# A change to a kernel

A Trainium2 kernel in raw Bass. Each change is traced through the code before it is run; then its result is given, and at the end why.

## The inputs

From the reference program:

~~~python
D_MODEL = 2048
BATCH = 1
SEQ = 256
DEPTH = 1
POOL_WIDTH = 1024
POOL_GROUPS = 4
POOL_WINDOWS = (2, 4, 8, 16)
POOL_GROUP_DIM = POOL_WIDTH // POOL_GROUPS
CONF_WIDTH = 1024
CONF_KERNEL = 31
SCONV_WIDTH = 1024
SCONV_KERNEL = 3
N_BRANCH = 3
OFF_POOL = POOL_WIDTH
OFF_CONF = OFF_POOL + 2 * CONF_WIDTH
OFF_SCONV = OFF_CONF + 3 * SCONV_WIDTH
D_IN = OFF_SCONV + N_BRANCH * D_MODEL
D_FF = 5504
FFN_KERNEL = 3
EPS = 1e-6
DEPTH_2 = 2
GRID_W = 64
CTX_LEN = 256
HD = 64
H_A = 8
D_A = H_A * HD
H_B = 12
HKV_B = 4
D_B = H_B * HD
KV_B = HKV_B * HD
H_C = 6
NOPE_C = 128
ROPE_DIM = 64
QK_C = NOPE_C + ROPE_DIM
V_C = 128
D_C = H_C * V_C
Q_LORA = 768
KV_LORA = 512
D_MIX = D_A + D_B + D_C
N_IN = 3 * D_A + D_B + 2 * KV_B + Q_LORA + KV_LORA + ROPE_DIM + D_MIX
NA_ROWS = 8
NA_COLS = 16
SW_WINDOW = 128
SW_BLOCK = 128
Q_BLOCK = 128
ROPE_BASE = 10000.0
ADA_SCALE = 0.5
NEG_INF = -1e30
_drawn_inputs = setup_inputs
def setup_inputs(seed=0):
    out = dict(first_inputs(seed))
    for name, value in second_inputs(seed + 1).items():
        if name != "x":
            out[name + "_2"] = value
    return out
def setup_inputs(seed=0):
    import zlib
    import numpy as np
    out = dict(_drawn_inputs(seed))
    spreads = {}
    factors = {'gate_b': 8.0,
     'pool_scale': 2.673,
     'conf_conv_b': 4.894,
     'conf_ln_g': 3.374,
     'conf_ln_b': 8.0,
     'ctx_2': 3.242,
     'norm_w_2': 8.0,
     'b_ada_2': 8.0,
     'qn_a_2': 8.0,
     'kn_a_2': 8.0,
     'rpb_a_2': 8.0,
     'qn_b_2': 8.0,
     'kn_b_2': 8.0,
     'sink_b_2': 8.0,
     'qa_norm_2': 8.0,
     'kva_norm_2': 8.0,
     'w_qb_2': 4.386,
     'qn_c_2': 8.0,
     'kn_c_2': 8.0}
    for name, (base, spread) in spreads.items():
        noise = np.random.default_rng([zlib.crc32(name.encode()), seed]).standard_normal(out[name].shape)
        drawn = base * np.exp(spread * noise) if base else spread * noise
        out[name] = __import__('jax').numpy.asarray(drawn.astype(out[name].dtype))
    for name, factor in factors.items():
        out[name] = (out[name] * factor).astype(out[name].dtype)
    return out
~~~

## The kernel

This version passes the check below. Parts that the changes do not touch are left out, as marked.

~~~python
from contextlib import ExitStack
import numpy as np
import concourse.bass as bass
from concourse import mybir
F32 = mybir.dt.float32
F32R = mybir.dt.float32r
ALU = mybir.AluOpType
ACT = mybir.ActivationFunctionType
AX_X = mybir.AxisListType.X
P = 128
D = 2048
S = 256
KD = D // P
EPS = 1e-6
SLOTS = 8
HI_SLOTS = 4
QW = 8 * P
BANKS = 4
# ... lines 19 to 25 left out
KB = BR // P
# ... lines 27 to 32 left out
FF_CH = D_FF // P
FF_GROUP = 8
FF_GROUPS = FF_CH // FF_GROUP
FF_REST = FF_CH - FF_GROUPS * FF_GROUP
# ... lines 37 to 49 left out
MOD_FFN = [0, 2, 2, 0, 2, 2, 2, 0, 2, 2, 0, 2, 2, 2, 0, 2] + [0] * LATE + [2, 0] * 5 + [0] * 3
assert len(MOD_FFN) == 2 * FF_GROUP + KD and sum(MOD_FFN) == 32
def weave(quarters, mods, before=0, lags=(0, 1, 2)):
    out, pos, cpos, a, n = [], 0, 0, 0, len(quarters)
# ... lines 54 to 73 left out
FFN_WEAVE = weave([2] * 2 * FF_GROUP + [1] * KD, MOD_FFN, lags=(0, 2, 3))
REST_WEAVE = weave([2] * 2 * FF_REST + [1] * KD, [0] * (2 * FF_REST + KD))
# ... lines 76 to 83 left out
FFN_BLOCKS = sum(MOD_FFN) // 8
# ... lines 85 to 97 left out
Q0, T0 = {}, {}
_q = _t = 0
for _name, _nq, _nt in PHASES:
    Q0[_name], T0[_name] = _q, _t
    _q, _t = _q + _nq, _t + _nt
NQ = _q
def _banks():
    banks, free, last = [], [], {}
    for name, _, nt in PHASES:
        for t in range(nt):
            ts = len(banks)
# ... lines 109 to 115 left out
BANK, FREE = _banks()
# ... lines 117 to 127 left out
        elif name in ("z0", "z1"):
# ... lines 129 to 134 left out
SQ = _converted()
# ... lines 136 to 165 left out
def repeat(eng, count, body, peel=0):
    n = count - peel
    if n > 1:
        with eng.Fori(0, n) as i:
            body(i)
    elif n == 1:
        body(0)
    for i in range(n, count):
        body(i)
# ... lines 175 to 178 left out
def build(nc, stream, xT, ctxT, params, consts, natten, out):
    resid = nc.dram_tensor("resid_dram", (P, KD * 2 * S), F32, kind="Internal").ap()
    KIB = 1024
# ... lines 182 to 202 left out
    hcat = sb("hcat", [KD, 4 * S], F32R, "hcat")
    thirdcat = sb("thirdcat", [KB, 2 * S], F32R, "q")
# ... lines 205 to 232 left out
    hfull = sb("hfull", [2, 2, S], F32, "q", 28 * KIB)
    ln_sum = sb("ln_sum", [2, S], F32, "q", 20 * KIB)
    up = sb("up", [S], F32, "work", 6 * KIB)
# ... lines 236 to 238 left out
    tmp = sb("tmp", [2, 2 * S], F32, "work", 12 * KIB)
# ... lines 240 to 256 left out
    with ExitStack() as ctx:
        psum = ctx.enter_context(nc.psum_tensor("psum", [P, 8, 512], F32))
        def sem(name):
            return ctx.enter_context(nc.semaphore(name))
        raw_in = [sem(f"raw_in{i}") for i in range(SLOTS)]
        hi_ready = sem("hi_ready")
        lo_ready = sem("lo_ready")
        weights_used = sem("weights_used")
        psum_free = sem("psum_free")
# ... lines 266 to 326 left out
        ycat_hi = sem("ycat_hi")
        ycat_lo = sem("ycat_lo")
        spilled = sem("spilled")
        half_done = sem("half_done")
        resid_in = [sem(f"resid_in{i}") for i in range(2)]
        out_done = sem("out_done")
        x_tile = sem("x_tile")
# ... lines 334 to 339 stand in the diff
        h_lo = sem("h_lo")
        ones = cv("ones")
        halves = cv("halves")
        jobs = []
        src_no = cat_no = pair_no = 0
        def job(name, srcs, n, width, scale=(), cat=(), after=None, roped=False, eps=EPS, at_=None, pairs=None):
            nonlocal src_no, cat_no, pair_no
# ... lines 347 to 354 left out
        JOBS_OF = {}
# ... lines 356 to 359 left out
        def rst_of(j, p0=0, p1=P):
            w = jobs[j]["width"]
            if jobs[j]["at"]:
                return jobs[j]["at"][1][p0:p1]
            return cq_rst[p0:p1, 0:w] if jobs[j]["name"] == "cq" else rst[p0:p1, j % 2, 0:w]
# ... lines 365 to 373 left out
        group("norm2", lambda: running("norm2", racc[:, 0, 0:S], 0, rst[:, 0, 0:S]))
        group("hc0", lambda: running("hc0", racc[:, 0, S:2 * S], S, rst[:, 0, S:2 * S], (0, 1)))
# ... lines 376 to 511 left out
        def pair_of(l, kind, c, qt):
            q0 = P * qt
# ... lines 514 to 524 left out
            elif kind == "b":
                t = c // 3
                u.update(qk=[[(qkv[r, c, q0:q0 + P], qkv[r, 6 + t, k0:k0 + nk]) for r in halves_]], v=[P * t, P * t + HD],
                         nv=HD, y=X[:, 4 + c, q0:q0 + P], sink=H_B * l + B_ORDER[2 * c])
# ... lines 529 to 531 left out
            else:
                u.update(qk=[[(cqk[:, 2 * c + a, q0:q0 + P], cqk[:, KN + 2 * c + a, k0:k0 + nk]) for a in range(2)],
                             [(cqk[r, QROPE + c, q0:q0 + P], cqk[r, KR + c, k0:k0 + nk]) for r in halves_]],
                         v=[P * (2 * c), P * (2 * c + 1)], nv=P, y=X[:, 10 + 2 * c:12 + 2 * c, q0:q0 + P])
# ... lines 536 to 550 left out
            z0 = sum(Z_SPLIT[l][:"ab".index(kind) + 1])
            for s, p in at.items():
                assert p < 2 or pairs[PAIRS_OF[f"{kind}{l}"][p - 2]]["c"] + (0 if kind == "a" else 4) < z0 + (s - 2) // 4
            return at
        PIECE = {"pooled": 0, "sconv": 8, "acc": 16, "ffn": 32}
        XT = {"wo": 0, "ffn": KD, "out0": 2 * KD, "out1": 3 * KD + 1}
        RS = {"ln": 0, "wo": KB, "ctx": KB + KD, "ffn": KB + 2 * KD, "out0": KB + 3 * KD}
# ... lines 558 to 563 stand in the diff
        @block.sync
        def _(sp):
            def x_piece(i):
                n = KD // X_PIECES
                sp.dma_start(X[:, n * i:n * i + n, 0:S], xT[:, n * i:n * i + n, :]).then_inc(x_in[i], 16)
            def first(n):
                sp.wait_ge(weights_used, n + 1)
# ... lines 571 to 573 left out
            first(0)
            x_piece(1)
            first(1)
# ... lines 577 to 579 left out
            for n in range(2, 5):
                first(n)
            sp.dma_start(par[:, KD:], params[:, KD:]).then_inc(params_in, 16)
            first(5)
            sp.dma_start(con[:, 2 * P:], consts[:, 2 * P:CO["invcount"]]).then_inc(consts_in, 16)
            sp.dma_start(invcount[:, :], consts[:, CO["invcount"]:]).then_inc(consts_in, 16)
            first(6)
            first(7)
            def load(n0, i):
                for k in range(SLOTS):
                    n = n0 + SLOTS * i + k
                    sp.wait_ge(weights_used, n + 1)
# ... lines 592 to 594 left out
            n = SLOTS
            while n < NQ:
                turns = 0
                while n % SLOTS == 0 and n + SLOTS * (turns + 1) <= NQ and \
                        not any(n + SLOTS * turns + k in CHUNKS for k in range(SLOTS)):
# ... lines 600 to 603 left out
                else:
                    sp.wait_ge(weights_used, n + 1)
                    w = used(n, 0)
                    sp.dma_start(raw[:, n % SLOTS, 0:w], stream[n][:, 0:w]).then_inc(raw_in[n % SLOTS], 16)
# ... lines 608 to 614 left out
        def _(act):
            def hi(c, d=0):
# ... lines 617 to 620 left out
                act.wait_ge(raw_in[slot], 16 * (s // SLOTS + 1) + 16 // SLOTS * d)
                act.wait_ge(weights_used, (SQ[c - HI_SLOTS] + SLOTS if c >= HI_SLOTS else HI_SLOTS + c) + d + 1)
                n = used(s, d)
                act.activation(whi[:, c % HI_SLOTS, 0:n], raw[:, slot, 0:n], ACT.Copy).then_inc(hi_ready, 1)
# ... lines 625 to 659 left out
            def piece(n, nb, cat, k, c0):
                act.wait_ge(piece_ready, n + nb + 1)
                act.activation(pick(cat, k, c0, c0 + S), tmp[:, n % 2, 0:S], ACT.Copy).then_inc(piece_hi, 1)
            def of_tile(func, dst, bank, s, d, no, nb, bias=0.0, width=S, scale=1.0):
                act.wait_ge(weights_used, s + d + SLOTS + 1)
# ... lines 665 to 671 left out
            def pair(j, m):
# ... lines 673 to 681 left out
                act.activation(hcat[:, 2 * m:2 * m + 2, S * c:S * c + S], hfull[:, n % 2, :, :],
                               ACT.Copy).then_inc(h_hi, 1)
# ... lines 684 to 701 left out
            def conf(i):
                for k in range(8):
                    if not (isinstance(i, int) and k + AHEAD < FRONT):
                        hi(C0["conf"] + k + AHEAD, 8 * i)
                    if k % 2 == 1:
                        act.wait_ge(h1_tmp, 4 * i + (k // 2 + 1))
                        act.activation(pick(hcat, 4 * i + k // 2, 0, S), tmp[:, k // 2 % 2, 0:S],
                                       ACT.Copy).then_inc(h1_hi, 1)
# ... lines 710 to 717 left out
            for k in range(16):
                hi(C0["pool"] + k + AHEAD)
                if k % 2 == 1:
                    t = k // 2
                    act.wait_ge(weights_used, Q0["pool"] + k + SLOTS + 1)
                    if t >= 2:
                        act.wait_ge(piece_ready, PIECE["pooled"] + t - 1)
                    act.activation(pool_input(t)[:, PADW:], psum[:, (T0["pool"] + t) % BANKS, 0:S],
                                   ACT.Copy).then_inc(pool_copied, 1)
                    act.drain().then_inc(psum_free, 1)
# ... lines 728 to 742 left out
            for k in range(2):
                hi(C0["mix"] + k + AHEAD)
                act.wait_ge(weights_used, Q0["mix"] + k + SLOTS + 1)
# ... lines 746 to 769 left out
            def ln_at(t):
# ... lines 771 to 776 left out
                elif t == 8:
                    root(JOBS_OF["ln"][0])
                elif t in (10, 11):
# ... lines 780 to 782 left out
                elif t in (12, 13):
                    for k in four:
                        act.wait_ge(ln_ready, KB + k + 1)
                        act.activation(thirdcat[:, k, 0:S], conv[:, k, :], ACT.Copy).then_inc(ln_act, 1)
# ... lines 787 to 789 left out
            def y_hi(l, g):
# ... lines 791 to 795 left out
                act.activation(hcat[:, at:at + b - a, 0:chunks_w(l)], X[:, a:b, 0:chunks_w(l)], ACT.Copy).then_inc(ycat_hi, 1)
# ... lines 797 to 801 left out
            def wo(i):
                for k in range(8):
                    hi(C0["wo"] + k + AHEAD, 8 * i)
                    if k % 2 == 1:
                        t, d = k // 2, 4 * i
                        act.wait_ge(x_tile, XT["wo"] + t + d + 1)
                        act.wait_ge(rsq_used, RS["wo"] + t + d + 1)
                        act.activation(pick(hcat, 4 * i + t, 0, S), pick(X, 4 * i + t, 0, S), ACT.Identity,
# ... lines 810 to 817 stand in the diff
                        no = SIG["ffn"] + c + cb
                        act.wait_ge(gate_ready, c + cb + d + 1)
                        act.wait_ge(sig_used, no + d + 1)
                        act.activation(sig[:, no % 2, :], half[:, c % 2, :], ACT.Sigmoid).then_inc(sig_ready, 1)
                    elif 0 < t <= 2 * n:
                        piece(PIECE["ffn"] + c + cb, d, thirdcat, c, 0)
                    if e["nq"] == 2:
                        hi(c0 + e["cpos"] + 1 + AHEAD, FFN_Q * g)
                    if at_:
                        at_(t)
            def rest_extra(t):
                if t == 0:
                    root(JOBS_OF["norm2"][0])
                if t >= 2 * FF_REST:
                    k = t - 2 * FF_REST
# ... lines 833 to 835 left out
            def ctx_extra(t):
                m = t - 2 * FF_GROUP
                if t == 1:
                    root(JOBS_OF["hc0"][0])
                if m >= 0 and m % 2 == 1:
                    pair(JOBS_OF["hc0"][0], m // 2)
            def finished(k):
                act.wait_ge(x_tile, XT["ffn"] + k + 1)
                act.wait_ge(rsq_used, RS["ffn"] + k + 1)
                square(RS["ffn"] + k, k % 2, 0, [lambda: X[:, k, 0:S]] * 2, [fin_gain[:, k:k + 1], 1.0])
            def last_extra(t):
                if t == 0:
                    act.wait_ge(vector_stage, STAGE["silu_c"])
                    act.activation(fin_gain[:, :], fin_gain[:, :], ACT.Sqrt)
# ... lines 850 to 859 stand in the diff
                first = T0[f"{name}{l}"]
                for u, (s, nq) in enumerate(t[0:2] for t in tiles_):
                    hi(SQ.index(s) + AHEAD)
                    if name == "a" and l and Z_PAIRS + u < KD // 2:
                        pair(JOBS_OF["hc1"][0], Z_PAIRS + u)
                    for_heads(items[u], first, l)
                    if nq == 2:
                        hi(SQ.index(s) + 1 + AHEAD)
                return items[len(tiles_):]
            def for_heads(todo, first, l):
                for it in sorted(todo, key=lambda it: it[0] not in ("sq", "csq")):
                    if it[0] == "fin":
                        root(it[1])
                    elif it[0] == "csq":
# ... lines 874 to 877 left out
                        if C["psum"]:
                            act.wait_ge(weights_used, tiles_of_c[l][C["tile"]][0] + SLOTS + 1)
                        else:
                            act.wait_ge(psum_free, copied(first, C["tile"]))
# ... lines 882 to 884 left out
                    elif it[0] in ("kfin", "qfin"):
                        col_root(l, it[1] + (3 if it[0] == "qfin" else 0))
                    elif it[0] == "vt":
                        n = it[1]
                        act.wait_ge(vt_ready, n + 1)
                        act.activation(vtok[:, :, vts[n][1]:vts[n][1] + P],
                                       psum[:, 7, :].rearrange("p (t c) -> p t c", t=4),
                                       ACT.Copy).then_inc(vt_used, 1)
                    elif it[0] == "cat" and it[2] < len(jobs[it[1]]["cat"]):
                        cat_hi_part(jobs[it[1]], it[2])
                    elif it[0] == "sq":
                        act.wait_ge(psum_free, copied(first, it[4]))
# ... lines 897 to 914 left out
            def transposed(no):
# ... lines 916 to 919 left out
                act.activation(probsT[:, :, 0:nk], psum[:, T_BANK:T_BANK + 2, 0:nk], ACT.Copy).then_inc(pt_ready, 1)
# ... lines 921 to 993 left out
        def _(vec):
# ... lines 995 to 998 left out
            def lo(c, d=0, dc=None):
# ... lines 1000 to 1003 left out
                vec.wait_ge(hi_ready, c + (d if dc is None else dc) + 1)
                n = used(s, d)
                vec.tensor_tensor(wlo[:, slot, 0:n], raw[:, slot, 0:n], whi[:, c % HI_SLOTS, 0:n].bitcast(F32),
                                  ALU.subtract).then_inc(lo_ready, 1)
            def tile_done(s, d):
                vec.wait_ge(weights_used, s + d + SLOTS + 1)
# ... lines 1010 to 1022 left out
            def deviation(j):
# ... lines 1024 to 1026 left out
                vec.tensor_scalar(r, sum_of(j), 1.0 / J["n"], J["eps"], ALU.mult,
                                  ALU.add).then_inc(stat_ready, 1)
# ... lines 1029 to 1054 left out
            def pair(j, m, between=None):
# ... lines 1056 to 1064 left out
                if m:
                    vec.wait_ge(h_hi, n + 2)
                    vec.tensor_tensor(hcat[:, 2 * m - 2:2 * m, 2 * S + S * c:3 * S + S * c], hfull[:, (n - 1) % 2, :, :],
                                      hcat[:, 2 * m - 2:2 * m, S * c:S * c + S].bitcast(F32),
                                      ALU.subtract).then_inc(h_lo, 1)
# ... lines 1070 to 1078 left out
            vec.sem_inc(psum_free, BANKS)
# ... lines 1080 to 1083 left out
            for i in range(X_PIECES):
                n = KD // X_PIECES
                for k in range(n * i, n * i + n):
                    vec.wait_ge(xg_hi, k + 1)
                    vec.scalar_tensor_tensor(hcat[:, k, 3 * S:4 * S], X[:, k, 0:S], pv("norm1_g", k),
                                             hcat[:, k, S:2 * S].bitcast(F32), ALU.mult, ALU.subtract).then_inc(xg_lo, 1)
# ... lines 1090 to 1097 left out
            def conf(i):
                for k in range(8):
                    s, d = Q0["conf"] + k, 8 * i
                    ps = psum[:, (T0["conf"] + k // 2) % BANKS, 0:S]
                    if k % 2 == 1:
                        kk = 4 * i + k // 2
                        vec.wait_ge(h1_hi, 4 * i + (k // 2 + 1))
                        vec.tensor_tensor(pick(hcat, kk, 2 * S, 3 * S), tmp[:, k // 2 % 2, 0:S],
                                          pick(hcat, kk, 0, S).bitcast(F32), ALU.subtract).then_inc(h1_lo, 1)
# ... lines 1107 to 1111 left out
                    elif k % 4 == 1:
                        tile_done(s, d)
                        vec.tensor_tensor(half[:, 1, :], ps, rst_of(norm1), ALU.mult).then_inc(psum_free, 1)
                    else:
                        tile_done(s, d)
                        vec.tensor_tensor(half[:, 0, :], ps, rst_of(norm1), ALU.mult).then_inc(psum_free, 1)
# ... lines 1118 to 1137 left out
            def piece_low(n, cat, k, c0, loff):
                vec.wait_ge(piece_hi, n + 1)
                vec.tensor_tensor(cat[:, k, c0 + loff:c0 + loff + S], tmp[:, n % 2, 0:S], cat[:, k, c0:c0 + S].bitcast(F32),
                                  ALU.subtract).then_inc(piece_lo, 1)
# ... lines 1142 to 1167 left out
            def sconv(i):
                for k in range(24):
# ... lines 1170 to 1177 left out
                    if k % 6 == 3:
# ... lines 1179 to 1181 left out
                        vec.tensor_tensor(half[:, 0, :], psum[:, bank, 0:S], sig[:, no % 2, :],
                                          ALU.mult).then_inc(psum_free, 2)
# ... lines 1184 to 1190 left out
                    if k % 6 == 5:
# ... lines 1192 to 1194 left out
                        vec.tensor_tensor(tmp[:, n % 2, 0:S], psum[:, bank, 0:S], half[:, 1, :],
                                          ALU.mult).then_inc(psum_free, 1)
# ... lines 1197 to 1199 left out
            vec.wait_ge(piece_lo, PIECE["sconv"] + KB - 1 + 2)
            piece_low(PIECE["sconv"] + KB - 1, hcat, KB - 1, S, 2 * S)
            for k in range(2):
                lo(C0["mix"] + k + AHEAD)
                for m in range(4):
                    t = 4 * k + m
                    vec.wait_ge(mixed_hi, t + 1)
                    vec.scalar_tensor_tensor(hcat[:, KB + t, 3 * S:4 * S], psum[:, BANK[T0["mix"] + t], 0:S],
                                             pv("pool_scale", t), hcat[:, KB + t, S:2 * S].bitcast(F32), ALU.mult,
                                             ALU.subtract).then_inc(psum_free, 1)
            vec.drain().then_inc(mixed_lo, 1)
            def branch(name):
                def body(i):
                    for k in range(24):
                        s, d = Q0[name] + k, 24 * i
                        lo(C0[name] + k + AHEAD, d)
                        if k % 3 == 2:
# ... lines 1217 to 1222 left out
                            vec.tensor_tensor(dst, psum[:, (T0[name] + 2 * t + 1) % BANKS, 0:S], sig[:, no % 2, :],
                                              ALU.mult).then_inc(psum_free, 2)
# ... lines 1225 to 1229 left out
                            else:
                                n = PIECE["acc"] + t
                                vec.wait_ge(piece_lo, n + 8 * i + 1)
                                vec.tensor_tensor(tmp[:, n % 2, 0:S], acc, dst, ALU.add).then_inc(piece_ready, 1)
# ... lines 1234 to 1275 left out
            def y_lo(l, g):
# ... lines 1277 to 1279 left out
                vec.tensor_tensor(hcat[:, at:at + b - a, 2 * S:2 * S + w], X[:, a:b, 0:w],
                                  hcat[:, at:at + b - a, 0:w].bitcast(F32), ALU.subtract).then_inc(ycat_lo, 1)
            def mean_squares(l, g):
# ... lines 1283 to 1298 left out
                vec.tensor_tensor(st, own, other, ALU.add).then_inc(col_used, 1)
                fence()
                vec.tensor_scalar(st, st, 1.0 / QK_C, EPS, ALU.mult, ALU.add).then_inc(mean_sq_ready, 1)
# ... lines 1302 to 1319 left out
            def add_up(bank, j):
                xj = pick(X, j, 0, S)
                vec.tensor_tensor(xj, psum[:, bank, 0:S], xj, ALU.add).then_inc(psum_free, 1)
# ... lines 1323 to 1332 left out
            vec.tensor_scalar(fin_gain[:, :], fin_gain[:, :], EPS, None, ALU.add)
            stage("silu_c")
            def wo(i):
                for k in range(8):
                    s, d = Q0["wo"] + k, 8 * i
                    if k % 2 == 0:
                        lo(C0["wo"] + k + AHEAD, d)
# ... lines 1340 to 1342 left out
                    add_to_x((T0["wo"] + k // 2) % BANKS, j)
                    lo(C0["wo"] + k + AHEAD, d)
                    vec.wait_ge(norm2_hi, 4 * i + (k // 2 + 1))
                    vec.scalar_tensor_tensor(pick(hcat, j, 2 * S, 3 * S), pick(X, j, 0, S), pv("norm2_g", j),
                                             pick(hcat, j, 0, S).bitcast(F32), ALU.mult,
                                             ALU.subtract).then_inc(norm2_lo, 1)
            repeat(vec, 4, wo)
# ... lines 1350 to 1354 left out
            def mod_add(e, block0):
                for b in e["add"]:
                    vec.wait_ge(fold_ready, block0 + b + 1)
                    parts = psum[:, 6, :].rearrange("p (j g r) -> p r j g", j=4, r=32)
                    for c in range(2):
                        vec.tensor_reduce(row_sum[:, c, :], parts[:, c, :, :], AX_X, ALU.add)
                    fence()
                    for c in range(2):
# ... lines 1363 to 1369 stand in the diff
                        lo(c0 + e["cpos"] + k + AHEAD, d, FFN_C * g)
                    if at_:
                        at_(t)
                    s = q0 + e["pos"] + e["nq"] - 1
                    tile_done(s, d)
                    if t < 2 * n:
# ... lines 1376 to 1383 stand in the diff
                        axpy(dst[:, 1:S], up[:, 0:S - 1], pv("ffn_w", w0 + 1))
                        fence()
                        axpy(dst[:, 2:S], up[:, 0:S - 2], pv("ffn_w", w0))
                        if v == 0:
                            vec.drain().then_inc(gate_ready, 1)
                        else:
                            no, m = SIG["ffn"] + cb + c, PIECE["ffn"] + cb + c
                            fence()
                            vec.wait_ge(sig_ready, no + cd + 1)
                            gate = half[:, c % 2, :]
                            vec.tensor_tensor(gate, gate, sig[:, no % 2, :], ALU.mult)
                            vec.drain().then_inc(sig_used, 1)
                            vec.wait_ge(piece_lo, m + cd + 1)
                            vec.tensor_tensor(tmp[:, m % 2, 0:S], gate, dst, ALU.mult).then_inc(piece_ready, 1)
                    elif at_ is last_extra:
                        add_to_x((t0 + t) % BANKS, t - 2 * n)
                    else:
                        add_up((t0 + t) % BANKS, t - 2 * n)
                    mod_add(e, FFN_BLOCKS * g + block0)
                    mod_rows(e, s, d)
# ... lines 1404 to 1409 stand in the diff
                    gains(0)
                if t == 1:
                    deviation(JOBS_OF["hc0"][0])
                if m >= 0 and m % 2 == 1:
                    pair(JOBS_OF["hc0"][0], m // 2)
            def last_extra(t):
                if t == 0:
                    pair(JOBS_OF["hc0"][0], KD // 2)
# ... lines 1418 to 1424 stand in the diff
                for u, (s, nq) in enumerate(t[0:2] for t in tiles_):
                    if name == "a" and l and Z_PAIRS + u <= KD // 2:
                        pair(JOBS_OF["hc1"][0], Z_PAIRS + u)
                    if u < len(tiles_) - 1 or name != "c":
                        lo(SQ.index(s) + AHEAD)
                    for_heads(items[u], l)
                    if nq == 2:
                        lo(SQ.index(s) + 1 + AHEAD)
                    w, dst, j = tiles_[u][5:8]
                    tile_done(s + nq - 1, 0)
                    ps = psum[:, BANK[T0[f"{name}{l}"] + u], 0:w]
                    if name == "c" and u >= 23 and (u - 23) % 3 == 0:
                        vec.wait_ge(csq_ready, CSQS * l + 7 + u - 23 + 1)
                        vec.tensor_scalar(dst[:, j, 0:w], ps, pv("qn_cr", l), None, ALU.mult).then_inc(psum_free, 1)
                        vec.drain().then_inc(rope_in, 1)
                    else:
                        vec.tensor_copy(dst[:, j, 0:w], ps).then_inc(psum_free, 1)
# ... lines 1442 to 1444 left out
            def for_heads(todo, l):
                for it in todo:
# ... lines 1447 to 1450 left out
                    elif it[0] == "kpe":
# ... lines 1452 to 1454 left out
                    elif it[0] == "rope":
                        r = it[1]
                        t = tmp[:, r % 2, 0:S]
# ... lines 1458 to 1521 left out
            def z_done(l, z):
# ... lines 1523 to 1525 left out
                vec.scalar_tensor_tensor(X[:, z, 0:w], tmp[:, no % 2, 0:w], 1.0, psum[:, BANK[T0[name] + t], 0:w], ALU.add,
                                         ALU.mult).then_inc(psum_free, 1)
# ... lines 1528 to 1556 left out
            for l in range(LAYERS):
# ... lines 1558 to 1606 left out
                def out_tile(l, j, bank, s, d):
# ... lines 1608 to 1622 left out
                    last.then_inc(psum_free, 1)
                def out_tiles(i):
                    for k in range(8):
                        lo(C0["out1"] + k + AHEAD, 8 * i)
                        if k % 2 == 1:
                            out_tile(1, 4 * i + k // 2, BANK[T0["out1"] + k // 2], Q0["out1"] + k, 8 * i)
# ... lines 1629 to 1634 left out
                else:
                    gains(1)
                    for t, e in enumerate(OUT_WEAVE):
                        for k in range(2 if t < KD - 1 else 1):
                            lo(C0["out0"] + 2 * t + k + AHEAD)
                        s = Q0["out0"] + e["pos"] + 1
                        out_tile(0, t, BANK[T0["out0"] + t], s, 0)
# ... lines 1642 to 1645 left out
        def _(pe):
            def weight(c, col, n=P):
                return whi[:, c % HI_SLOTS, col:col + n], wlo[:, SQ[c] % SLOTS, col:col + n]
            def tile(s, d, ts, td, cat, c0, loff, width, nq=2, nch=8, k0=0, ready=None, beside_=None):
                pe.wait_ge(psum_free, FREE[ts] + td)
                dst = psum[:, BANK[ts], 0:width]
                for q in range(nq):
                    pe.wait_ge(lo_ready, s + q + d + 1)
                    if ready:
                        ready(q)
                    for k in range(nch):
                        kk = (k0 + 8 * q + k) % KD
                        h, l_ = weight(s + q, P * k)
                        pe.matmul(dst, h, cat[:, kk, c0:c0 + width], start=(q == 0 and k == 0), stop=False)
                        pe.matmul(dst, h, cat[:, kk, c0 + loff:c0 + loff + width], start=False, stop=False)
                        last = pe.matmul(dst, l_, cat[:, kk, c0:c0 + width], start=False,
                                         stop=(q == nq - 1 and k == nch - 1))
                        if k == nch - 1:
# ... lines 1664 to 1669 stand in the diff
                        tile(C0[name] + 2 * t, 2 * step * i, T0[name] + t, step * i, cat, c0, loff, width, k0=k0)
                if not skip:
                    repeat(pe, count // step, body)
                else:
                    body(0, skip)
                    with pe.Fori(1, count // step) as i:
                        body(i)
            def mod_quarters(mods, q0, d):
                for m, (pos, a) in enumerate(mods):
                    s, q = q0 + pos, a % 8
                    if m % 2 == 0:
                        for s_ in (q0 + pos_ for pos_, _ in mods[m:m + 2]):
                            pe.wait_ge(raw_in[s_ % SLOTS], 16 * (s_ // SLOTS + 1) + 16 // SLOTS * d)
                    for k in range(2):
                        j = 2 * q + k
                        g = j % 4
                        last = pe.matmul(psum[32 * g:32 * g + 32, 4 + a // 8 % 2, :], cs[:, j, :],
                                         raw[:, s % SLOTS, 512 * k:512 * k + 512], start=(j < 4), stop=(j >= 12))
                    last.then_inc(weights_used, 1)
            def mod_fold(e, block0):
                for b in e["fold"]:
                    pe.wait_ge(rows_ready, block0 + b + 1)
# ... lines 1692 to 1694 left out
            def first_two(name, ready):
                s, t, width = C0[name], T0[name], S
                pe.wait_ge(psum_free, FREE[t + 1])
                def one(tile_, kk):
                    h, l_ = weight(s + 2 * tile_ + kk // 8, P * (kk % 8))
                    dst = psum[:, (t + tile_) % BANKS, 0:width]
                    pe.matmul(dst, h, hcat[:, kk, 0:width], start=(kk == 0), stop=False)
                    pe.matmul(dst, h, hcat[:, kk, 2 * S:2 * S + width], start=False, stop=False)
                    return pe.matmul(dst, l_, hcat[:, kk, 0:width], start=False, stop=(kk == KD - 1))
                pe.wait_ge(lo_ready, s + 1)
                for k in range(0, KD, 2):
# ... lines 1706 to 1708 left out
                    if kk == 7:
                        last.then_inc(weights_used, 1)
                    if k == 0:
                        pe.wait_ge(lo_ready, s + 3)
# ... lines 1713 to 1715 left out
                last.then_inc(weights_used, 2)
                pe.wait_ge(lo_ready, s + 4)
                for kk in range(8, KD):
                    last = one(1, kk)
                last.then_inc(weights_used, 1)
# ... lines 1721 to 1723 left out
            def ctx_part(tile_, q):
                s = C0["z0"] + 2 * tile_ + q
                pe.wait_ge(lo_ready, s + 1)
                dst = psum[:, (T0["z0"] + tile_) % BANKS, S:2 * S]
                for k in range(8):
                    kk = 8 * q + k
                    h, l_ = weight(s, P * k)
# ... lines 1731 to 1753 left out
            pe.sem_inc(weights_used, SLOTS)
            HC = (hcat, 0, 2 * S, S)
            pe.wait_ge(psum_free, 1)
            for kk in range(KD):
                if kk % 8 == 0:
                    pe.wait_ge(lo_ready, kk // 8 + 1)
                pe.wait_ge(xg_lo, kk + 1)
                h, l_ = weight(kk // 8, P * (kk % 8))
# ... lines 1762 to 1764 left out
                if kk % 8 == 7:
                    last.then_inc(weights_used, 1)
# ... lines 1767 to 1774 left out
            pe.wait_ge(piece_lo, PIECE["sconv"] + 2)
            for k in range(2):
                s = C0["mix"] + k
                pe.wait_ge(lo_ready, s + 1)
                for m in range(4):
                    t = 4 * k + m
                    pe.wait_ge(psum_free, FREE[T0["mix"] + t])
                    dst = psum[:, BANK[T0["mix"] + t], 0:S]
                    for c in range(2):
                        h, l_ = weight(s, P * (2 * m + c))
# ... lines 1785 to 1788 left out
                last.then_inc(weights_used, 1)
            def branch(name, cat, c0, loff, k0):
                def body(i):
                    for t in range(8):
                        s, ts = C0[name] + 24 * i + 3 * t, T0[name] + 16 * i + 2 * t
                        tile(s, 0, ts, 0, *HC)
                        tile(s + 2, 0, ts + 1, 0, cat, c0, loff, S, nq=1, k0=k0)
# ... lines 1796 to 1799 left out
            def ln_at(t):
# ... lines 1801 to 1803 left out
                elif t == 7:
                    run_job(JOBS_OF["ln"][0])
            pe.wait_ge(piece_lo, PIECE["acc"] + 2)
# ... lines 1807 to 1810 left out
            branch("br_b", thirdcat, 0, S, 0)
            tile(C0["wo"], 0, T0["wo"], 0, hcat, S, 2 * S, S,
                 ready=lambda q: pe.wait_ge(piece_lo, PIECE["acc"] + 8 * q + 8 + 2))
            tiles("wo", 16, 4, hcat, S, 2 * S, S, skip=1)
            def late(q0, d, t0, td, nch, ready):
                for first in (True, False):
                    if not first:
                        ready()
                    for t in range(LATE):
                        if first:
                            pe.wait_ge(psum_free, t0 + t + td + 1)
                        for kk in range(nch - 1) if first else (nch - 1,):
                            h, l_ = weight(q0 + t, P * kk)
                            if first and kk == 0:
                                pe.wait_ge(lo_ready, q0 + t + d + 1)
                            dst = psum[:, (t0 + t) % BANKS, 0:S]
                            pe.matmul(dst, h, thirdcat[:, kk, 0:S], start=(kk == 0), stop=False)
                            pe.matmul(dst, h, thirdcat[:, kk, S:2 * S], start=False, stop=False)
# ... lines 1829 to 1841 stand in the diff
                        late(s, dc, t0 + t, td, n, lambda: ready(n))
                    elif t >= 2 * n + LATE:
                        tile(s, dc, t0 + t, td, thirdcat, 0, S, S, nq=1, nch=n)
                    mod_fold(e, FFN_BLOCKS * g + block0)
                    mod_quarters(e["mods"], q0, FFN_Q * g)
                    if at_ is not None and t == 0:
                        run_job(at_)
            pe.wait_ge(vector_stage, STAGE["silu_c"])
# ... lines 1850 to 1858 stand in the diff
                for u, (s, nq, nch, cat, k0, w) in enumerate(t[0:6] for t in tiles_):
                    if u == 1 and PAIRS_OF[f"{name}{l}"][0]:
                        pe.wait_ge(o_used, PAIRS_OF[f"{name}{l}"][0])
                    for_heads(items[u], first, l)
                    ready = None
                    if name == "a" and l and u == 4:
                        ready = lambda q: pe.wait_ge(h_lo, jobs[JOBS_OF["hc1"][0]]["pair0"] + 4 * q + 4 + 2)
# ... lines 1866 to 1869 left out
                    tile(SQ.index(s), 0, first + u, 0, cat, 0, 2 * S, w, nq=nq, nch=nch, k0=k0, ready=ready)
                return items[len(tiles_):]
            def for_heads(todo, first, l):
                for it in todo:
                    if it[0] == "sum":
                        sums(it[1], it[2], it[3])
                    elif it[0] == "col":
# ... lines 1877 to 1888 left out
                    elif it[0] == "spread":
# ... lines 1890 to 1909 left out
                    elif it[0] == "vt":
                        n, t = it[1], it[2]
                        pe.wait_ge(psum_free, copied(first, t))
# ... lines 1913 to 1971 left out
            def last_out0(c, quarters=(0, 1)):
                s, bank = C0["out0"] + OUT_WEAVE[-1]["cpos"], 5 if c else BANK[T0["out0"] + KD - 1]
                if not c:
                    pe.wait_ge(psum_free, FREE[T0["out0"] + KD - 1])
                for q in quarters:
                    pe.wait_ge(lo_ready, s + q + 1)
                    for k in range(8):
                        kk = 8 * q + k
                        h, l_ = weight(s + q, P * k)
# ... lines 1981 to 1984 left out
                    if c:
                        last.then_inc(weights_used, 1)
                return last
            def out_chunks(l, t, a, b):
                s, ts, w = C0[f"out{l}"] + 2 * t, T0[f"out{l}"] + t, chunks_w(l)
                dst = psum[:, BANK[ts], 0:w]
                if a == 0:
                    pe.wait_ge(psum_free, FREE[ts])
                for kk in range(a, b):
                    if kk in (a, 8):
                        pe.wait_ge(lo_ready, s + kk // 8 + 1)
                    if kk in [first for first, _ in YCAT]:
                        pe.wait_ge(ycat_lo, len(YCAT) * l + sum(first <= kk for first, _ in YCAT))
                    h, l_ = weight(s + kk // 8, P * (kk % 8))
# ... lines 1999 to 2002 left out
                    if kk % 8 == 7:
                        last.then_inc(weights_used, 1)
            for l in range(LAYERS):
                w = chunks_w(l)
                e = Z_WEAVE[l][0]
                if l == 0:
                    pe.wait_ge(h_lo, jobs[JOBS_OF["hc0"][0]]["pair0"] + KD // 2 + 2)
                    pe.wait_ge(psum_free, T0["z0"] + 2)
# ... lines 2011 to 2025 left out
                        tile(C0[f"z{l}"] + e["cpos"], 0, T0[f"z{l}"] + t, 0, hcat, 0, 2 * S, w)
# ... lines 2027 to 2033 left out
                pe.wait_ge(psum_free, BANKS + 1 + max(t for t in q_tiles if BANK[t] in (S_BANK, S_BANK + 1)))
# ... lines 2035 to 2066 left out
        def _(pool):
            def piece(n, nb, cat, k, c0, loff):
                pool.wait_ge(piece_hi, n + nb + 1)
                pool.tensor_tensor(pick(cat, k, c0 + loff, c0 + loff + S), tmp[:, n % 2, 0:S],
                                   pick(cat, k, c0, c0 + S).bitcast(F32), ALU.subtract).then_inc(piece_lo, 1)
# ... lines 2072 to 2100 left out
            for c in range(KB - 1):
                piece(PIECE["sconv"] + c, 0, hcat, c, S, 2 * S)
# ... lines 2103 to 2105 left out
            pool.tensor_tensor(ln_sum[:, 0, :], conv[:, 0, :], conv[:, 1, :], ALU.add)
            for k in range(2, KB):
                pool.drain()
                pool.tensor_tensor(ln_sum[:, 0, :], ln_sum[:, 0, :], conv[:, k, :], ALU.add)
            pool.drain().then_inc(conv_pool, 1)
            def add_square(no, ring, d, acc):
                pool.wait_ge(rsq_ready, no + d + 1)
                pool.tensor_tensor(acc, acc, rsq[:, ring, 0:acc.shape[-1]], ALU.add)
# ... lines 2114 to 2119 left out
            for t in range(KD):
                piece(PIECE["acc"] + t, 0, hcat, t, S, 2 * S)
            pool.wait_ge(vector_stage, STAGE["acc_cat"])
            pool.dma_start(X[:, :, S:2 * S], ctxT).then_inc(ctx_in, 16)
            def wo(i):
                for t in range(4):
                    add_square(RS["wo"] + t, t % 2, 4 * i, racc[:, 0, 0:S])
            pool.memset(racc[:, :, :], 0.0)
            pool.drain()
            repeat(pool, 4, wo)
            pool.drain().then_inc(sq_ready, 1)
            for c in range(FF_REST):
                piece(PIECE["ffn"] + c, 0, thirdcat, c, 0, S)
            for k in range(KD):
                add_square(RS["ctx"] + k, k % 2, 0, racc[:, 0, S:2 * S])
            pool.drain().then_inc(sq_ready, 1)
# ... lines 2136 to 2142 stand in the diff
            def biases_in(name):
                for n in PAIRS_OF[name]:
                    b = pairs[n]["bias"]
                    if b is not None:
                        if b >= BIASES:
                            prev = next(u for u in pairs if u["bias"] == b - BIASES)
                            pool.wait_ge(max_ready, prev["no"] + 1)
# ... lines 2150 to 2176 left out
def _stream(w):
# ... lines 2178 to 2188 left out
    up = _quarters(w["ffn_up"][0])
# ... lines 2190 to 2197 left out
    for g in range(-1, FF_GROUPS):
        b = FF_REST + FF_GROUP * (g + 1)
        a = 0 if g < 0 else FF_REST + FF_GROUP * g
        weave_ = FFN_WEAVE if g >= 0 else REST_WEAVE
# ... lines 2202 to 2307 left out
~~~

## The check

Each version is built for the chip and then run in the instruction-level simulator with its race detector on. The run must end, and the outputs must be finite and agree with the reference within bounds. A version can fail by a data race, a semaphore race, a deadlock, NaN or inf, wrong values, a read of memory that it has not written, or a refusal by the build. The simulator fills memory that was never written with NaN and refuses most reads of bytes that still belong to an earlier tile. The race detector takes semaphore waits and drains, with what follows from them, as order. Queue order serves between TensorE's matmuls and transposes, except in the row-tile case below; on another engine it does not order a compute instruction's write after an earlier compute instruction's read, whatever the distance. It also counts as data races, when nothing orders them, two engines on one PSUM bank and 32-partition quadrant, reads included; two matmuls from different row tiles of one tiling mode into one bank and quadrant; and two Pool instructions in which different Q7 cores both read or both write the same 16 partitions, the cores being counted from each operand's start partition. A wait on an engine's compute instruction covers its earlier compute instructions. Most reads of SBUF or PSUM bytes last written under another tensor's name are refused, padding included.

## Change 1, to the kernel above

~~~diff
--- before.py
+++ after.py
@@ -334,6 +334,11 @@
         rsq_ready = sem("rsq_ready")
         rsq_used = sem("rsq_used")
         norm2_hi = sem("norm2_hi")
+        norm2_rst = sem("norm2_rst")
+        h2_tmp = sem("h2_tmp")
+        h2_hi = sem("h2_hi")
+        h2_lo = sem("h2_lo")
+        up_right = sem("up_right")
         norm2_lo = sem("norm2_lo")
         scaled_ready = sem("scaled_ready")
         h_hi = sem("h_hi")
@@ -558,6 +563,8 @@
         SIG = {"conf": 0, "sconv": 8, "br_c": 16, "br_a": 32, "br_b": 48, "ffn": 64, "z0": 64 + FF_CH, "z1": 64 + FF_CH + KD}
         Z_TILE = [[(name, t) for name, n in zip((f"z{l}", f"za{l}", f"zb{l}"), Z_SPLIT[l]) for t in range(n)]
                   for l in range(LAYERS)]
+        def h2_stage(k):
+            return hfull[:, k // 2 % 2, k % 2, :]
         def pool_input(t):
             return upad[:, 0, :] if t % 2 else upad_even
         block = ctx.enter_context(nc.Block())
@@ -810,8 +817,13 @@
                                        scale=pv("norm2_g", 4 * i + t)).then_inc(norm2_hi, 1)
                         square(RS["wo"] + t, t % 2, d, [lambda: pick(X, 4 * i + t, 0, S)], [1.0])
             repeat(act, 4, wo)
-            def ffn(weave_, c0, cb, n, g=0, at_=None):
+            def ffn(weave_, c0, cb, n, g=0, at_=None, wide=None):
                 for t, e in enumerate(weave_):
+                    if wide is not None and 0 < t <= 2 * n:
+                        ts = T0["ffn"] + 32 * wide + t - 1
+                        act.wait_ge(weights_used, SQ[c0 + weave_[t - 1]["cpos"] + 1] + SLOTS + 1)
+                        act.wait_ge(psum_free, BANKS + ts - 1)
+                        act.activation(tmp[:, (t - 1) % 2, S:2 * S], psum[:, BANK[ts], S:2 * S], ACT.Copy).then_inc(up_right, 1)
                     hi(c0 + e["cpos"] + AHEAD, FFN_Q * g)
                     c, d = (t - 1) // 2, FF_GROUP * g
                     if 0 < t <= 2 * n and t % 2 == 1:
@@ -850,10 +862,15 @@
                     act.drain()
                 if t > 2 * FF_GROUP:
                     finished(t - 2 * FF_GROUP - 1)
+            def norm_extra(t):
+                k = t - 2
+                if 0 <= k < KD:
+                    act.wait_ge(h2_tmp, k + 1)
+                    act.activation(hcat[:, k, S:2 * S], h2_stage(k), ACT.Copy).then_inc(h2_hi, 1)
             ffn(REST_WEAVE, C0["ffn_rest"], 0, FF_REST, at_=rest_extra)
             for g in range(FF_GROUPS):
                 ffn(FFN_WEAVE, C0["ffn"] + FFN_C * g, FF_REST + FF_GROUP * g, FF_GROUP,
-                    at_={FF_GROUPS - 2: ctx_extra, FF_GROUPS - 1: last_extra}.get(g))
+                    at_={0: norm_extra, FF_GROUPS - 2: ctx_extra, FF_GROUPS - 1: last_extra}.get(g), wide=g if g else None)
             finished(KD - 1)
             def projected(name, l):
                 tiles_, items = projections(name, l)
@@ -1363,7 +1380,7 @@
                         j = 4 * block0 + 4 * b
                         dst = ada_t[:, c, j:j + 4] if isinstance(j, int) else ada_t[:, c, bass.ds(j, 4)]
                         vec.tensor_tensor(dst, row_sum[:, c, :], pv("b_ada", j, 4), ALU.add)
-            def ffn(weave_, c0, q0, t0, cb, block0, n, g=0, at_=None):
+            def ffn(weave_, c0, q0, t0, cb, block0, n, g=0, at_=None, wide=None):
                 d = FFN_Q * g
                 for t, e in enumerate(weave_):
                     for k in range(e["nq"]):
@@ -1376,8 +1393,13 @@
                         c, v, cd = t // 2, t % 2, FF_GROUP * g
                         dst = half[:, 2 * v + c % 2, :]
                         w0 = ((cd + (cb + c)) * 2 + v) * FF_K
-                        vec.tensor_tensor(up[:, :], psum[:, (t0 + t) % BANKS, 0:S], rst_of(JOBS_OF["norm2"][0]),
-                                          ALU.mult).then_inc(psum_free, 1)
+                        if wide is None:
+                            vec.tensor_tensor(up[:, :], psum[:, (t0 + t) % BANKS, 0:S], rst_of(JOBS_OF["norm2"][0]),
+                                              ALU.mult).then_inc(psum_free, 1)
+                        else:
+                            vec.wait_ge(up_right, 2 * FF_GROUP * (wide - 1) + t + 1)
+                            vec.tensor_tensor(up[:, :], psum[:, (t0 + t) % BANKS, 0:S], tmp[:, t % 2, S:2 * S],
+                                              ALU.add).then_inc(psum_free, 1)
                         fence()
                         vec.tensor_scalar(dst, up[:, :], pv("ffn_w", w0 + 2), None, ALU.mult)
                         fence()
@@ -1404,6 +1426,7 @@
             def rest_extra(t):
                 if t == 0:
                     deviation(JOBS_OF["norm2"][0])
+                    vec.drain().then_inc(norm2_rst, 1)
             def ctx_extra(t):
                 m = t - 2 * FF_GROUP
                 if t == 0:
@@ -1418,7 +1441,8 @@
             ffn(REST_WEAVE, C0["ffn_rest"], Q0["ffn_rest"], T0["ffn_rest"], 0, 0, FF_REST, at_=rest_extra)
             for g in range(FF_GROUPS):
                 ffn(FFN_WEAVE, C0["ffn"] + FFN_C * g, Q0["ffn"] + FFN_Q * g, T0["ffn"] + 32 * g,
-                    FF_REST + FF_GROUP * g, FFN_BLOCKS * g, FF_GROUP, at_={FF_GROUPS - 2: ctx_extra, FF_GROUPS - 1: last_extra}.get(g))
+                    FF_REST + FF_GROUP * g, FFN_BLOCKS * g, FF_GROUP, at_={FF_GROUPS - 2: ctx_extra, FF_GROUPS - 1: last_extra}.get(g),
+                    wide=g if g else None)
             stage("x_ffn")
             def projected(name, l):
                 tiles_, items = projections(name, l)
@@ -1664,6 +1688,18 @@
                             last.then_inc(weights_used, 1)
                         if beside_ and k % 4 == 3:
                             beside_(2 * q + k // 4)
+            def wide_tile(s, ts, c0):
+                pe.wait_ge(psum_free, FREE[ts])
+                for q in range(2):
+                    pe.wait_ge(lo_ready, s + q + 1)
+                    for k in range(8):
+                        h, l_ = weight(s + q, P * k)
+                        both = hcat[:, 8 * q + k, :].rearrange("p (l t c) -> p t l c", l=2, t=2)[:, c0 // S, :, :]
+                        pe.matmul(psum[:, BANK[ts], :].rearrange("p (l c) -> p l c", l=2), h, both,
+                                  start=(q == 0 and k == 0), stop=False)
+                        last = pe.matmul(psum[:, BANK[ts], 0:S], l_, both[:, 0, :], start=False,
+                                         stop=(q == 1 and k == 7))
+                    last.then_inc(weights_used, 1)
             def tiles(name, count, step, cat, c0, loff, width, skip=0, k0=0):
                 def body(i, t0=0):
                     for t in range(t0, step):
@@ -1829,13 +1865,15 @@
                             last = pe.matmul(dst, l_, thirdcat[:, kk, 0:S], start=False, stop=not first)
                         if not first:
                             last.then_inc(weights_used, 1)
-            def ffn(weave_, c0, q0, t0, cb, block0, n, g=0, at_=None, first=None):
+            def ffn(weave_, c0, q0, t0, cb, block0, n, g=0, at_=None, first=None, wide=False):
                 def ready(k):
                     pe.wait_ge(piece_lo, FF_GROUP * g + (PIECE["ffn"] + cb + k + 2))
                 dc, td = FFN_C * g, 32 * g
                 for t, e in enumerate(weave_):
                     s = c0 + e["cpos"]
-                    if t < 2 * n:
+                    if t < 2 * n and wide:
+                        wide_tile(s, t0 + t, S)
+                    elif t < 2 * n:
                         tile(s, dc, t0 + t, td, *HC, ready=first if t == 0 else None)
                     elif t == 2 * n:
                         ready(n - 1)
@@ -1850,9 +1888,11 @@
             ffn(REST_WEAVE, C0["ffn_rest"], Q0["ffn_rest"], T0["ffn_rest"], 0, 0, FF_REST, at_=JOBS_OF["norm2"][0],
                 first=lambda q: pe.wait_ge(norm2_lo, 8 * q + 8))
             for g_ in range(FF_GROUPS):
+                if g_ == 1:
+                    pe.wait_ge(h2_lo, KD)
                 ffn(FFN_WEAVE, C0["ffn"] + FFN_C * g_, Q0["ffn"] + FFN_Q * g_, T0["ffn"] + 32 * g_,
                     FF_REST + FF_GROUP * g_, FFN_BLOCKS * g_, FF_GROUP,
-                    at_=JOBS_OF["hc0"][0] if g_ == FF_GROUPS - 2 else None)
+                    at_=JOBS_OF["hc0"][0] if g_ == FF_GROUPS - 2 else None, wide=g_ > 0)
             def projected(name, l):
                 tiles_, items = projections(name, l)
                 first = T0[f"{name}{l}"]
@@ -2136,7 +2176,26 @@
             def ffn_group(g):
                 for c in range(FF_GROUP):
                     piece(PIECE["ffn"] + FF_REST + c, FF_GROUP * g, thirdcat, c, 0, S)
-            repeat(pool, FF_GROUPS, ffn_group)
+            def h2_product(k):
+                pool.tensor_tensor(h2_stage(k), hcat[:, k, 0:S].bitcast(F32), hcat[:, k, 2 * S:3 * S].bitcast(F32), ALU.add)
+                pool.drain()
+                pool.tensor_tensor(h2_stage(k), h2_stage(k), rst_of(JOBS_OF["norm2"][0]), ALU.mult)
+                pool.drain().then_inc(h2_tmp, 1)
+            def h2_low(k):
+                pool.wait_ge(h2_hi, k + 1)
+                pool.tensor_tensor(hcat[:, k, 3 * S:4 * S], h2_stage(k), hcat[:, k, S:2 * S].bitcast(F32),
+                                   ALU.subtract).then_inc(h2_lo, 1)
+            pool.wait_ge(norm2_rst, 1)
+            pool.wait_ge(weights_used, Q0["wo"] + 31 + SLOTS + 1)
+            for t in range(KD + 2):
+                if t >= 2 and t % 2 == 0:
+                    piece(PIECE["ffn"] + FF_REST + t // 2 - 1, 0, thirdcat, t // 2 - 1, 0, S)
+                if t >= 2:
+                    h2_low(t - 2)
+                if t < KD:
+                    h2_product(t)
+            with pool.Fori(1, FF_GROUPS) as g_:
+                ffn_group(g_)
             for k in range(KD):
                 add_square(RS["ffn"] + k, k % 2, 0, racc[:, 1, :])
             pool.drain().then_inc(sq_ready, 2)
~~~

### Trace

1. Hunks in order.
- Five semaphores are added: norm2_rst, h2_tmp, h2_hi, h2_lo and up_right.
- `h2_stage(k)` names quarter `[k//2%2, k%2]` of `hfull`.
- ACT `ffn` gains `wide`: a copy from `psum[:, BANK[ts], S:2*S]` to `tmp[:, (t-1)%2, S:2*S]`, incrementing up_right.
- `norm_extra` writes `hcat[:, k, S:2*S]` in group 0.
- Vector `ffn` adds the two PSUM halves when wide, and `rest_extra` increments norm2_rst.
- PE gains `wide_tile`, used for groups above 0, and a wait on h2_lo.
- Pool builds h2 in 18 turns, then runs `Fori(1, FF_GROUPS)`.

2. Sizes. D_FF is 5504, so FF_CH=43, FF_GROUPS=5 and FF_REST=3. Groups are 0..4. Groups 1..4 are wide. `ctx_extra` runs in group 3 and `last_extra` in group 4. Each FFN_WEAVE has 16 up/gate tiles and 16 down tiles.

3. Is the `wide_tile` operand legal and correct? `hcat[:, kk, :]` is 1024 columns, split as l=2, t=2, c=256. Index `c0//S` = 1 gives columns 256:512 and 768:1024, that is, hi and lo of h2. Dim 0 stays the partition. The output has 512 fp32, exactly one bank. The first matmul starts the group over the bank. The wlo matmul accumulates only into 0:S. Left plus right gives h·hi + l·hi + h·lo, which matches the three-product scheme. The bytes are written by ACT and Pool in group 0, and `pe.wait_ge(h2_lo, KD)` with 16 increments covers them. Each low part follows its hi through h2_hi.

4. Can the ACT copy and the Vector add collide on a bank? ACT waits for weights_used of tile ts, then psum_free at `BANKS + ts - 1`, so tile ts-2 has been evacuated. Vector may then be on ts-1, another bank of four. Vector reads bank ts only after `vec.wait_ge(up_right, 16*(wide-1)+t+1)`. For wide=1, t=0 that is 1; for wide=4, t=15 it is 64 = 4*16. The tmp half that ACT overwrites was last read for ts-2 or an earlier tile, which the psum_free wait covers. The piece data sits in `tmp[..., 0:S]`, a different range. No fault here.

5. Does that wait stall the hi stream? At turn t ACT waits for tile t-1, whose weights were converted in earlier turns thanks to AHEAD. Vector's `lo` of turn t-1 needs hi of turn t-1, already issued. No cycle.

6. Pool stage reuse. `h2_product(t)` writes slot t%4. The last user is chunk t-4. `h2_low(t-4)` ran at turn t-2 after h2_hi reached t-3, so ACT's read is finished, and the drains in `h2_product(t-1)` separate Pool's own read. First turn: t=0 writes slot 0 after norm2_rst≥1, which follows Vector's deviation and thus its norm2 low writes. The weights_used wait to the end of wo covers PE reads of hcat S:2S. At t=2, piece 0 needs ACT's piece at ACT turn 2, then `h2_low(0)` needs `norm_extra(2)`, the same ACT turn. At t=17, `h2_low(15)` needs ACT turn 17, below 32. This progresses. What else lives in "q" at 28 KiB is partly in left-out lines.

7. Who else writes hcat columns S:2S and 3S:4S while groups 1..4 read them? ACT's `pair` writes `hcat[:, 2*m:2*m+2, S*c:S*c+S]`, and Vector's `pair` writes `2*S + S*c:3*S + S*c`. For hc0 the job is `running("hc0", racc[:, 0, S:2*S], S, ..., (0, 1))`, fed by the context at `X[:, :, S:2*S]`. Which c? With c=0 the old group 4, which reads `HC = (hcat, 0, 2*S, S)`, would lose its h. The context part also goes to `psum[..., S:2*S]` in `ctx_part`, alongside a 512-wide `hcat, 0` operand. Hence c=1: hi at S:2S, lo at 3S:4S. These are exactly the columns that now hold h2.

8. When do they write? `ctx_extra(t)` has m = t-16 and runs `pair(..., m // 2)` for odd m: turn 17 gives pair 0 (chunks 0,1), turn 31 gives pair 7 (chunks 14,15). Vector writes the low part of pair m-1 inside pair m, so the low part of chunks 14,15 comes from `pair(JOBS_OF["hc0"][0], KD // 2)` at turn 0 of group 4's `last_extra`. The diff leaves all of this in place.

9. Group 3's own reads: its wide tiles are turns 0..15. Vector's pair at turn 17 follows `tile_done` of turn 16, so these reads are over. Group 3 is unharmed.

10. Group 4: PE is called with `wide=g_ > 0`, so its turn 0 reads chunks 0..15 at S:2S and 3S:4S. By then most of them hold the normalised context, not h2. What orders PE's turn 0 against Vector's write of `hcat[:, 14:16, 3*S:4*S]`? PE waits psum_free for its bank, whose last tile is group 3's turn 28, and lo_ready for chunks s and s+1. Vector ran those `lo` calls earlier, since each turn converts `cpos + k + AHEAD`; they precede `at_(0)` in its queue. h2_lo was only waited for before group 1. None of these waits covers the pair write. In the other direction, Vector's `pair(8)` waits on h_hi from ACT and follows `tile_done` of group 3's turn 31, but not PE's group 4 read of chunks 14 and 15. So a Vector write and a TensorE read of the same SBUF bytes are unordered, on every schedule.

11. The ACT hi write of chunks 14,15 at group 3's turn 31 is equally loose: PE's waits concern chunks whose hi and lo were issued before it. Even were all this ordered, group 4 would multiply the up weights by the context's norm, so the FFN contribution of 8 of 43 chunks would be wrong.

12. Weighing. The new PSUM handshake, the stage ring and the Pool loop hold on the printed lines. The reuse of hcat S:2S and 3S:4S across groups 3 and 4 fails: h2 is still live in group 4 while hc0's pairs overwrite it. Wrong values follow too, but the unordered access is met while the FFN is still running, before any output is compared. The forecast is a data race between hc0's writes to hcat and group 4's wide matmuls.

Verdict before the run: it fails with a data race (chance of passing: 4 in 100).

### Result

The version failed with a data race.

~~~text
RaceCondition: Single-core race (core 0)
WRITE(hcat_53) without proper synchronization with prior op READ(hcat_53) which is PE instruction #11213, but this WRITE is only synchronized with PE instructions through #11160.
Prior Instruction I-23785 :  PE Matmult out=[dt.float32@psum_set+1024:[[4096, 128], [1, 512]]] in=[dt.float32r@hcat_53_set+12544:[[16384, 128], [512, 2], [1, 256]], dt.float32r@whi_51_set+3584:[[4096, 128], [1, 128]]] start_tensor_calc=False stop_tensor_calc=False tile_size=(128, 128) tile_position=(0, 0) 
Current Instruction I-9501 : DVE TensorTensor wait:S[h_hi]>=9 out=[dt.float32r@hcat_53_set+13056:[[16384, 128], [1024, 2], [1, 256]]] in=[dt.float32@hfull_82_set:[[1024, 128], [1, 512]], dt.float32@hcat_53_set+12544:[[16384, 128], [1024, 2], [1, 256]]] op=AluOpType.subtract  update:S[h_lo]++1
~~~

## Trying a fix

Steps 7 and 10 found this. Offset 13056 is chunk 12, column 3S; `h_hi>=9` marks Vector's `pair` with m=7, group 3's turn 31. PE #11213 reads chunk 12 in group 4's wide tile 0. Group 4 must return to the intact `HC` columns on all three engines.

~~~diff
--- before.py
+++ after.py
@@ -871,5 +871,6 @@
             for g in range(FF_GROUPS):
                 ffn(FFN_WEAVE, C0["ffn"] + FFN_C * g, FF_REST + FF_GROUP * g, FF_GROUP,
-                    at_={0: norm_extra, FF_GROUPS - 2: ctx_extra, FF_GROUPS - 1: last_extra}.get(g), wide=g if g else None)
+                    at_={0: norm_extra, FF_GROUPS - 2: ctx_extra, FF_GROUPS - 1: last_extra}.get(g),
+                    wide=g if 0 < g < FF_GROUPS - 1 else None)
             finished(KD - 1)
             def projected(name, l):
@@ -1443,5 +1444,5 @@
                 ffn(FFN_WEAVE, C0["ffn"] + FFN_C * g, Q0["ffn"] + FFN_Q * g, T0["ffn"] + 32 * g,
                     FF_REST + FF_GROUP * g, FFN_BLOCKS * g, FF_GROUP, at_={FF_GROUPS - 2: ctx_extra, FF_GROUPS - 1: last_extra}.get(g),
-                    wide=g if g else None)
+                    wide=g if 0 < g < FF_GROUPS - 1 else None)
             stage("x_ffn")
             def projected(name, l):
@@ -1893,5 +1894,5 @@
                 ffn(FFN_WEAVE, C0["ffn"] + FFN_C * g_, Q0["ffn"] + FFN_Q * g_, T0["ffn"] + 32 * g_,
                     FF_REST + FF_GROUP * g_, FFN_BLOCKS * g_, FF_GROUP,
-                    at_=JOBS_OF["hc0"][0] if g_ == FF_GROUPS - 2 else None, wide=g_ > 0)
+                    at_=JOBS_OF["hc0"][0] if g_ == FF_GROUPS - 2 else None, wide=0 < g_ < FF_GROUPS - 1)
             def projected(name, l):
                 tiles_, items = projections(name, l)
~~~

Group 4 reads columns 0:S and 2S:3S, which the h2 code only reads, and scales by `rst` as before the change. Groups 1 to 3 stay wide; their reads end at turn 15, before the first pair at turn 17. Counts agree: `up_right` reaches 48 and Vector's last wait is 48. A later reuse of `tmp` or `hfull` in left-out lines, or a value outside its bound, could still show, but both look unlikely. Chance of passing: 87 in 100.

The patched version passed the check.

The pass confirms that narrow up tiles in group 4 remove the race and that the values stay within bounds; it was not run on a chip. The patch cures the fault and gives up group 4's 16 wide tiles of 64. The three hunks were run only together. "Group 4 must return" is too strong: hc0's pairs could instead run after group 4's wide reads. That the read belongs to wide tile 0 rests partly on left-out counts.

## Why change 1 failed

The message states the rule that decides the case: a write must be synchronised with the prior read of the same bytes. Before the change, group 4's up tiles read `HC`, columns 0:S and 2S:3S, which hc0 does not write, so no wait was needed between those reads and the pairs. A chip could be harmed, since the engines are unsynchronised. Even the order write-then-read would multiply group 4's weights by the context (not run).

The trace in hindsight. The forecast was right. Steps 7 to 10 decided it, by finding hc0's pairs in the columns that group 4 reads. Step 10 follows the write of chunks 14 and 15 by `pair(8)`; the message names the sister write by `pair(7)`, one turn earlier. Step 7's c=1 rested on left-out lines of `pair`, and the offsets in the message confirm it. Steps 5 and 10 lean on the left-out value of `AHEAD`. Step 6 left the other tenants of "q" open; the patched version keeps the stage ring, and the check accepts it. Step 11's second fault, wrong FFN values in group 4, is absent from the patched version, whose group 4 reads the narrow operand. Its "Even were all this ordered" is too broad: it holds where the pairs write first, while pairs held back until after group 4's wide reads would leave h2 intact for them.

To carry over. When a change parks a new operand in idle columns of a shared buffer and reads it over several loop groups, list each later writer of those columns and compare its first turn with the last group's reads, since waits made for the old columns need not cover the new ones.
